# Two-layer trunk: latent attention with window pooling, retention, final norm

A Trainium2 kernel in Tile, and a series of changes to it. Each change is traced through the code, then its result is given.

The kernel holds 512 tokens transposed in SBUF. It runs an attention layer of eight heads with four window-pooling groups, then a retention layer of four heads and a final norm. Each fp32 operand of `mm3` is split into a float32r high part and a remainder, and `mm3` accumulates three TensorE products of these parts in a PSUM bank. ScalarE and VectorE split, scale and evacuate, GpSimd does the powers and some memsets, and DMAs from the sync queue bring most of the weights. All tiles come from tagged slots (`t`, `pt`, `qk`, `V`, `wH`, `raw` and others in SBUF; `mm`, `sc`, `tr` in PSUM), so Tile's dependencies and slot releases order the work. A few matmuls are also pinned with `tc.keep_in_program_order`.

## The inputs

The reference program's inputs, by name, type and shape:

~~~text
x: float32 [1, 512, 1024]
positions: int32 [1, 512]
a_norm_g: float32 [1, 1024]
a_w_in: float32 [1, 1024, 3648]
a_q_norm_g: float32 [1, 384]
a_w_uq: float32 [1, 384, 1536]
a_kv_norm_g: float32 [1, 128]
a_w_ukv: float32 [1, 128, 2048]
a_pool_w: float32 [1, 4, 256, 256]
a_pool_scale: float32 [1, 1024]
a_w_out: float32 [1, 2048, 1024]
r_norm_g: float32 [1, 1024]
r_w_in: float32 [1, 1024, 6144]
r_decay_fwd: float32 [1, 4]
r_decay_bwd: float32 [1, 4]
r_gn_g: float32 [1, 2048]
r_w_out: float32 [1, 2048, 1024]
final_norm_g: float32 [1024]
~~~

## The kernel

This version passes the check below.

~~~python
import math
from contextlib import ExitStack
import numpy as np
import concourse.bass as bass
import concourse.tile as tile
from concourse import mybir
from concourse._compat import with_exitstack
from concourse.masks import make_identity
F32 = mybir.dt.float32
F32R = mybir.dt.float32r
I32 = mybir.dt.int32
AF = mybir.ActivationFunctionType
ALU = mybir.AluOpType
AX = mybir.AxisListType
P = 128
T = 512
DM = 1024
EPS = 1e-6
TWO_PI = 2.0 * math.pi
INV_2PI = 1.0 / TWO_PI
PIECES = (6.28125, 0.0019378662109375, -2.562999725341797e-06, 3.968374073792802e-09)
RND = 12582912.0
PI_LO = 3.1415925
WINDOWS = (2, 4, 8, 16)
PAD = 16
QN, KVN, PSC, RN, GN = 0, 3, 4, 12, 20
NVEC = 36
@with_exitstack
def trunk(ctx: ExitStack, tc: tile.TileContext, x, positions, a_norm_g, a_w_in, a_q_norm_g, a_w_uq,
          a_kv_norm_g, a_w_ukv, a_pool_w, a_pool_scale, a_w_out, r_norm_g, r_w_in, r_decay_fwd,
          r_decay_bwd, r_gn_g, r_w_out, final_norm_g, freqs, edges, out):
    nc = tc.nc
    sb = ctx.enter_context(tc.tile_pool(name="sb", bufs=1))
    ps = ctx.enter_context(tc.tile_pool(name="ps", bufs=1, space=bass.MemoryType.PSUM))
    count = [0]
    BUFS = {"hT": 16, "xT": 8, "y": 8, "V": 8, "qk": 8, "pt": 8, "t": 8, "l1": 16, "g": 2,
            "raw": 3, "wH": 3, "wL": 3, "sm": 24}
    PBUFS = {"mm": 4, "sc": 2, "tr": 2}
    def S(tag, shape=(P, T), dt=F32):
        count[0] += 1
        return sb.tile(list(shape), dt, tag=tag, name=f"{tag}_{count[0]}", bufs=BUFS[tag])
    def C(name, shape, dt=F32):
        return sb.tile(list(shape), dt, tag=name, name=name, bufs=1)
    def PS(tag):
        count[0] += 1
        return ps.tile([P, T], F32, tag=tag, name=f"{tag}_{count[0]}", bufs=PBUFS[tag])
    mm = nc.tensor.matmul
    act = nc.scalar.activation
    V = nc.vector
    G = nc.gpsimd
    def f(ap):
        return ap.bitcast(F32)
    def mm3(pt, lH, lL, rH, rL, st, sp, pin=False):
        i = mm(pt, lhsT=lH, rhs=rH, start=st, stop=False)
        if pin:
            tc.keep_in_program_order(i)
        mm(pt, lhsT=lH, rhs=rL, start=False, stop=False)
        mm(pt, lhsT=lL, rhs=rH, start=False, stop=sp)
    def split(src, tag):
        h = S(tag, dt=F32R)
        l = S(tag, dt=F32R)
        nc.scalar.copy(h, src)
        V.tensor_sub(l, src, f(h))
        return h, l
    def wunit(src, *dims):
        return wsplit(*wload(src, *dims))
    def wload(src, *dims):
        n = int(np.prod(dims))
        names = "abc"[:len(dims)]
        pat = f"p ({' '.join(names)}) -> p {' '.join(names)}"
        kw = dict(zip(names, dims))
        raw = S("raw", (P, 1024))
        rv = raw[:, :n].rearrange(pat, **kw) if len(dims) > 1 else raw[:, :n]
        if isinstance(src, list):
            for i, one in enumerate(src):
                nc.sync.dma_start(rv[:, :, i], one)
        else:
            nc.sync.dma_start(rv, src)
        return raw, n, pat, kw, len(dims)
    def wsplit(raw, n, pat, kw, nd, cuts=1):
        h = S("wH", (P, 1024), F32R)
        l = S("wL", (P, 1024), F32R)
        for i in range(cuts):
            c = slice(i * n // cuts, (i + 1) * n // cuts)
            nc.scalar.copy(h[:, c], raw[:, c])
            V.tensor_sub(l[:, c], raw[:, c], f(h[:, c]))
        if nd > 1:
            return h[:, :n].rearrange(pat, **kw), l[:, :n].rearrange(pat, **kw)
        return h[:, :n], l[:, :n]
    w_in = a_w_in[0]
    vrow0 = S("t")[:8, :P]
    nc.scalar.dma_start(vrow0, a_norm_g.rearrange("o (k p) -> (o k) p", p=P))
    xt = [[None] * 4 for _ in range(4)]
    def load_x(q):
        for i in range(2):
            v = S("l1").rearrange("p (t n) -> p t n", t=2)
            nc.sync.dma_start(v, x[0, i * 256:(i + 1) * 256, q * 256:(q + 1) * 256]
                              .rearrange("(t p) n -> p t n", p=P))
            xt[2 * i][q] = v[:, 0]
            xt[2 * i + 1][q] = v[:, 1]
    def w_load(w, c0):
        return wload(w[:, c0:c0 + P].rearrange("(k p) n -> p k n", p=P), 8, P)
    def w_cols(w, c0):
        return wsplit(*w_load(w, c0))
    first = []
    load_x(0)
    raws = [w_load(w_in, 0)]
    load_x(1)
    raws.append(w_load(w_in, P))
    load_x(2)
    load_x(3)
    raws.append(w_load(w_in, 2 * P))
    fq = C("fq", (P, 4))
    nc.sync.dma_start(fq, freqs)
    posf = C("posf", (P, T))
    posi = S("V", dt=I32)
    nc.sync.dma_start(posi, positions[0].partition_broadcast(P))
    V.tensor_copy(posf, posi)
    ident = C("ident", (P, P))
    make_identity(nc, ident)
    ones = C("ones", (P, P), F32R)
    G.memset(f(ones), 1.0)
    ones_r = ones[:, 0:2]
    mhalf = C("mhalf", (P, 4))
    G.memset(mhalf, -0.5)
    vps = PS("tr")
    nc.tensor.transpose(vps[:, :8], vrow0, ident[:8, :8])
    cols0 = C("cols0", (P, 8))
    V.tensor_copy(cols0, vps[:, :8])
    cols = C("cols", (P, NVEC))
    def col(i):
        return cols[:, i:i + 1]
    def pow_mhalf(sums, scale):
        v = S("sm", (P, 4))
        V.tensor_scalar(out=v, in0=sums, scalar1=scale, scalar2=EPS, op0=ALU.mult, op1=ALU.add)
        r = S("sm", (P, 4))
        G.tensor_tensor(out=r, in0=v, in1=mhalf, op=ALU.pow)
        return r
    def token_sums(sq):
        h, l = split(sq, "t")
        pt = PS("tr")
        for t in range(4):
            tk = slice(t * P, (t + 1) * P)
            i = mm(pt[:, 2 * t:2 * t + 2], lhsT=h[:, tk], rhs=ones_r, start=True, stop=False)
            if t == 0:
                tc.keep_in_program_order(i)
            mm(pt[:, 2 * t:2 * t + 2], lhsT=l[:, tk], rhs=ones_r, start=False, stop=True)
        return pt[:, 0:8].rearrange("p (t o) -> p t o", o=2)[:, :, 0]
    def bcast(r, scale=1.0):
        if scale != 1.0:
            rs = S("sm", (P, 4))
            V.tensor_scalar(out=rs, in0=r, scalar1=scale, scalar2=1.0, op0=ALU.mult, op1=ALU.mult)
            r = rs
        rh = S("sm", (P, 4), F32R)
        V.tensor_copy(rh, r)
        rl = S("sm", (P, 4))
        V.tensor_sub(rl, r, f(rh))
        dh = S("t", dt=F32R)
        dl = S("t", dt=F32R)
        for t in range(4):
            tk = slice(t * P, (t + 1) * P)
            V.tensor_scalar(out=dh[:, tk], in0=ident, scalar1=f(rh)[:, t:t + 1], scalar2=1.0,
                            op0=ALU.mult, op1=ALU.mult)
            act(dl[:, tk], ident, AF.Copy, scale=rl[:, t:t + 1])
        pt = PS("tr")
        tc.keep_in_program_order(mm(pt, lhsT=ones, rhs=dh, start=True, stop=False))
        mm(pt, lhsT=ones, rhs=dl, start=False, stop=True)
        return pt
    later = []
    def tick(n):
        for _ in range(min(n, len(later))):
            later.pop(0)()
    def tables(ci, sgn, tag, work):
        r, k, kh, c, s = S(work), S(work), S(work), S(tag), S(tag)
        def ts(out, a, s1, s2, o0, o1):
            later.append(lambda: V.tensor_scalar(out=out, in0=a, scalar1=s1, scalar2=s2, op0=o0, op1=o1))
        def stt(out, a, sc, b, o1=ALU.add):
            later.append(lambda: V.scalar_tensor_tensor(out=out, in0=a, scalar=sc, in1=b, op0=ALU.mult, op1=o1))
        ts(r, posf, fq[:, ci:ci + 1], 1.0, ALU.mult, ALU.mult)
        ts(k, r, INV_2PI, RND, ALU.mult, ALU.add)
        ts(k, k, RND, 1.0, ALU.subtract, ALU.mult)
        ts(kh, k, 1.0 / 4096.0, RND, ALU.mult, ALU.add)
        ts(kh, kh, RND, 4096.0, ALU.subtract, ALU.mult)
        stt(k, kh, -1.0, k)
        for part in (kh, k):
            for pc in PIECES[:3]:
                stt(r, part, -pc, r)
        stt(k, kh, 1.0, k)
        stt(r, k, -PIECES[3], r)
        ts(k, r, INV_2PI, RND, ALU.mult, ALU.add)
        ts(k, k, RND, 1.0, ALU.subtract, ALU.mult)
        for pc in PIECES:
            stt(r, k, -pc, r)
        ts(r, r, PI_LO, -PI_LO, ALU.min, ALU.max)
        later.append(lambda: act(s, r, AF.Sin, scale=sgn))
        stt(k, r, -1.0, r, ALU.min)
        later.append(lambda: act(c, k, AF.Sin, bias=fq[:, 3:4]))
        return c, s
    hH, hL, xT = [], [], []
    for k in range(8):
        pt = PS(("tr", "tr", "sc", "sc")[k % 4])
        for t in range(4):
            nc.tensor.transpose(pt[:, t * P:(t + 1) * P], xt[t][k // 2][:, (k % 2) * P:(k % 2 + 1) * P], ident)
        h = S("hT", dt=F32R)
        l = S("hT", dt=F32R)
        xk = S("xT")
        act(h, pt, AF.Copy, scale=cols0[:, k:k + 1])
        V.scalar_tensor_tensor(out=l, in0=pt, scalar=cols0[:, k:k + 1], in1=f(h), op0=ALU.mult, op1=ALU.subtract)
        if k % 4 == 3:
            V.tensor_copy(xk, pt)
        else:
            nc.scalar.copy(xk, pt)
        if k % 2 and k < 7:
            first.append(wsplit(*raws[k // 2], cuts=2 if k == 1 else 1))
        hH.append(h)
        hL.append(l)
        xT.append(xk)
    vrow = S("t")[:NVEC, :P]
    for src, at, n in ((a_q_norm_g, QN, 3), (a_kv_norm_g, KVN, 1),
                       (a_pool_scale, PSC, 8), (r_norm_g, RN, 8), (r_gn_g, GN, 16)):
        nc.sync.dma_start(vrow[at:at + n, :], src.rearrange("o (k p) -> (o k) p", p=P))
    edge = C("edge", (P, 64))
    nc.sync.dma_start(edge, edges.partition_broadcast(P))
    dec = C("dec", (P, 8))
    nc.sync.dma_start(dec[:, 0:4], r_decay_fwd[0].partition_broadcast(P))
    nc.sync.dma_start(dec[:, 4:8], r_decay_bwd[0].partition_broadcast(P))
    vps = PS("tr")
    nc.tensor.transpose(vps[:, :NVEC], vrow, ident[:NVEC, :NVEC])
    V.tensor_copy(cols, vps[:, :NVEC])
    def gemm_T(w, c0, nm, evac, hH, hL, ready=None):
        for m in range(nm):
            uH, uL = ready[m] if ready and m < len(ready) else w_cols(w, c0 + m * P)
            pt = PS("mm")
            for k in range(8):
                mm3(pt, uH[:, k], uL[:, k], hH[k], hL[k], k == 0, k == 7)
            evac(m, pt)
            tick(2)
    cq = []
    def keep_R(m, pt):
        c = S("y")
        V.tensor_mul(c, pt, R)
        cq.append(c)
    held = []
    gemm_T(w_in, 0, 3, lambda m, pt: held.append(pt), hH, hL, first)
    ssq = C("ssq", (P, 16))
    for q in range(4):
        for t in range(4):
            junk = S("t")
            act(junk[:, 0:256], xt[t][q], AF.Square, accum_out=ssq[:, 4 * t + q:4 * t + q + 1])
    ss = S("sm", (P, 4))
    V.tensor_reduce(out=ss, in_=ssq.rearrange("p (t q) -> p t q", q=4), axis=AX.X, op=ALU.add)
    R = C("R", (P, T))
    rp = bcast(pow_mhalf(ss, 1.0 / DM))
    nc.scalar.copy(R, rp)
    for m in range(3):
        keep_R(m, held[m])
    gemm_T(w_in, 384, 1, keep_R, hH, hL)
    raw = S("raw", (P, 1024))
    r3 = raw[:, 0:512].rearrange("p (k n) -> p k n", k=8)
    nc.sync.dma_start(r3, w_in[:, 512:576].rearrange("(k p) n -> p k n", p=P))
    u = S("wH", (P, 1024), F32R)
    u3 = u.rearrange("p (k n) -> p k n", k=8)
    nc.scalar.copy(u3[:, :, 0:64], r3)
    V.tensor_sub(u3[:, :, 64:128], r3, f(u3[:, :, 0:64]))
    krp = PS("mm")
    for k in range(8):
        mm(krp, lhsT=u3[:, k], rhs=hH[k], start=k == 0, stop=False)
        mm(krp, lhsT=u3[:, k], rhs=hL[k], start=False, stop=k == 7)
    def rope_rows(pt, c, s):
        raw = S("t")
        sw = S("t")
        t1 = S("t")
        nc.scalar.copy(raw, pt)
        for b in range(4):
            o = b ^ 1
            nc.sync.dma_start(sw[b * 32:(b + 1) * 32], raw[o * 32:(o + 1) * 32])
        V.tensor_mul(t1, raw, c)
        V.tensor_mul(sw, sw, s)
        V.tensor_add(t1, t1, sw)
        return t1
    kr = S("y")
    low = S("t")
    nc.scalar.copy(low[0:64], krp[64:128])
    V.tensor_add(low[0:64], krp[0:64], low[0:64])
    V.tensor_mul(kr[0:64], low[0:64], R[0:64])
    nc.scalar.copy(kr[64:128], kr[0:64])
    def norm_T(cs, n, gcol, scale):
        sq = S("t")
        act(sq, cs[0], AF.Square)
        for c in cs[1:]:
            s2 = S("t")
            act(s2, c, AF.Square)
            V.tensor_add(sq, sq, s2)
        yield
        r = pow_mhalf(token_sums(sq), 1.0 / n)
        yield
        rb = bcast(r, scale)
        H, L = [], []
        for i, c in enumerate(cs):
            t = S("t")
            V.scalar_tensor_tensor(out=t, in0=c, scalar=col(gcol + i), in1=rb, op0=ALU.mult, op1=ALU.mult)
            h, l = split(t, "l1")
            H.append(h)
            L.append(l)
        yield H, L
    GATE = 1600
    def gate(mt):
        res = []
        def ev(m, pt):
            t = S("t")
            V.tensor_mul(t, pt, R)
            g = S("g")
            act(g, t, AF.Silu)
            res.append(g)
        gemm_T(w_in, GATE + mt * P, 1, ev, hH, hL)
        return res[0]
    POOL = 576
    W = T + 2 * PAD
    plu = {}
    def pool_in(gi):
        w = WINDOWS[gi]
        left = w // 2
        right = w - 1 - left
        dd = []
        def pool_ev(m, pt):
            u = S("pt", (P, W))
            G.memset(u[:, 0:PAD], 0.0)
            G.memset(u[:, PAD + T:], 0.0)
            V.tensor_mul(u[:, PAD:PAD + T], pt, R)
            cur, n, step = u, W, 1
            while step < w:
                nx = S("pt", (P, W))
                n -= step
                V.tensor_add(nx[:, 0:n], cur[:, 0:n], cur[:, step:step + n])
                cur = nx
                step *= 2
            at = PAD - left
            V.tensor_mul(cur[:, at:at + left], cur[:, at:at + left], edge[:, gi * 16:gi * 16 + left])
            if right:
                V.tensor_mul(cur[:, at + T - right:at + T], cur[:, at + T - right:at + T],
                             edge[:, gi * 16 + 8:gi * 16 + 8 + right])
            d = S("t")
            V.scalar_tensor_tensor(out=d, in0=cur[:, at:at + T], scalar=1.0 / w, in1=u[:, PAD:PAD + T],
                                   op0=ALU.mult, op1=ALU.subtract)
            dd.append(split(d, "qk"))
        gemm_T(w_in, POOL + gi * 256, 2, pool_ev, hH, hL)
        if gi % 2 == 0:
            plu[0] = wunit(a_pool_w[0, gi:gi + 2].rearrange("g (k p) n -> p (g k) n", p=P), 4, 256)
        return dd
    def pool_out(gi, dd, ytag, gs=None):
        plus = plu[0]
        res = []
        gs = gs or [gate(8 + gi * 2), gate(9 + gi * 2)]
        for m in range(2):
            pt = PS("mm")
            for k in range(2):
                ms = slice(m * P, (m + 1) * P)
                mm3(pt, plus[0][:, (gi % 2) * 2 + k, ms], plus[1][:, (gi % 2) * 2 + k, ms],
                    dd[k][0], dd[k][1], k == 0, k == 1)
            y = S("t")
            V.scalar_tensor_tensor(out=y, in0=pt, scalar=col(PSC + gi * 2 + m), in1=gs[m],
                                   op0=ALU.mult, op1=ALU.mult)
            res.append(split(y, ytag))
        return res
    norms = [norm_T(cq[0:3], 384, QN, 192.0 ** -0.5), norm_T(cq[3:4], 128, KVN, 1.0)]
    for n in norms:
        next(n)
    dd = pool_in(0)
    for n in norms:
        next(n)
    gs = [gate(8)]
    (qnH, qnL), (kvH, kvL) = [next(n) for n in norms]
    kvH, kvL = kvH[0], kvL[0]
    gs.append(gate(9))
    ys = pool_out(0, dd, "y", gs)
    uq = a_w_uq[0].rearrange("(k p) (h c) -> p k h c", p=P, c=192)
    ukv = a_w_ukv[0].rearrange("p (h c) -> p h c", c=256)
    wout = a_w_out[0]
    def w_out_quarter(kq, ys, evac):
        for mp in range(4):
            uH, uL = wunit(wout[kq * 512:(kq + 1) * 512, mp * 256:(mp + 1) * 256]
                           .rearrange("(k p) n -> p k n", p=P), 4, 256)
            for m2 in range(2):
                pt = PS("mm")
                for k in range(4):
                    mm3(pt, uH[:, k, m2 * P:(m2 + 1) * P], uL[:, k, m2 * P:(m2 + 1) * P],
                        ys[k][0], ys[k][1], k == 0, k == 3)
                evac(mp * 2 + m2, pt)
                tick(3)
    def add_xT(m, pt):
        V.tensor_add(xT[m], pt, xT[m])
    def values(g4):
        uH, uL = wunit(ukv[:, g4 * 4:(g4 + 1) * 4, 128:256], 4, P)
        uH = uH.rearrange("p a b -> p (a b)")
        uL = uL.rearrange("p a b -> p (a b)")
        vH, vL = [], []
        for t in range(4):
            pt = PS("mm")
            tk = slice(t * P, (t + 1) * P)
            mm3(pt, kvH[:, tk], kvL[:, tk], uH, uL, True, True)
            h, l = split(pt, "V")
            vH.append(h)
            vL.append(l)
        return vH, vL
    def q_rope(pair):
        uH, uL = wunit([uq[:, :, 2 * pair + i, 128:192] for i in range(2)], 3, 2, 64)
        pt = PS("mm")
        for k in range(3):
            mm3(pt, uH[:, k].rearrange("p a b -> p (a b)"), uL[:, k].rearrange("p a b -> p (a b)"),
                qnH[k], qnL[k], k == 0, k == 2)
        q = rope_rows(pt, CA, SA)
        s0 = S("l1", dt=F32R)
        s1 = S("l1", dt=F32R)
        nc.scalar.copy(s0[0:64], q[0:64])
        V.tensor_sub(s0[64:128], q[0:64], f(s0[0:64]))
        nc.scalar.copy(s1[64:128], q[64:128])
        V.tensor_sub(s1[0:64], q[64:128], f(s1[64:128]))
        return s0, s1
    knu = {}
    def qk_nope(h):
        uH, uL = wunit(uq[:, :, h, 0:128], 3, P)
        pt = PS("mm")
        for k in range(3):
            mm3(pt, uH[:, k], uL[:, k], qnH[k], qnL[k], k == 0, k == 2)
        q = split(pt, "qk")
        if h % 2 == 0:
            knu[0] = wunit(ukv[:, h:h + 2, 0:128], 2, P)
        uH, uL = knu[0]
        pt = PS("mm")
        mm3(pt, uH[:, h % 2], uL[:, h % 2], kvH, kvL, True, True)
        return q, split(pt, "qk")
    def scores(q, k, st):
        es = []
        for t in range(4):
            tk = slice(t * P, (t + 1) * P)
            pt = PS("sc")
            mm3(pt, q[0][:, tk], q[1][:, tk], k[0], k[1], True, False)
            mm(pt, lhsT=st[:, tk], rhs=KH, start=False, stop=False)
            mm(pt, lhsT=st[:, tk], rhs=KL, start=False, stop=True)
            mx = S("sm", (P, 4))
            V.tensor_reduce(out=mx[:, 0:1], in_=pt, axis=AX.X, op=ALU.max, negate=True)
            e = S("t")
            act(e, pt, AF.Exp, bias=mx[:, 0:1], accum_out=mx[:, 1:2])
            V.reciprocal(mx[:, 2:3], mx[:, 1:2])
            if t % 2:
                act(e, e, AF.Copy, scale=mx[:, 2:3])
            else:
                V.tensor_scalar_mul(e, e, mx[:, 2:3])
            es.append(e)
        return es
    def probs_T(es):
        pH, pL = [], []
        for j in range(4):
            pt = PS("tr")
            for t in range(4):
                nc.tensor.transpose(pt[:, t * P:(t + 1) * P], es[t][:, j * P:(j + 1) * P], ident)
            h, l = split(pt, "pt")
            pH.append(h)
            pL.append(l)
        return pH, pL
    def head_out(pp, vv, hc, g):
        pH, pL = pp
        pt = PS("mm")
        cs = slice(hc * P, (hc + 1) * P)
        for j in range(4):
            mm3(pt, vv[0][j][:, cs], vv[1][j][:, cs], pH[j], pL[j], j == 0, j == 3)
        y = S("t")
        V.tensor_mul(y, pt, g)
        return split(y, "y")
    CA, SA = tables(0, fq[:, 2:3], "l1", "V")
    tick(99)
    kq = rope_rows(kr, CA, SA)
    KH, KL = split(kq, "l1")
    ys += pool_out(1, pool_in(1), "y")
    w_out_quarter(2, ys, add_xT)
    vv = values(0)
    st = q_rope(0)
    qk = qk_nope(0)
    ys = []
    prev = None
    for h in range(8):
        es = scores(qk[0], qk[1], st[h % 2])
        if prev is not None:
            ys.append(head_out(*prev))
        if h == 4:
            vv = values(1)
        if h < 7:
            qk = qk_nope(h + 1)
        g = gate(h)
        if h == 4:
            w_out_quarter(0, ys, add_xT)
            ys = []
        if h % 2 == 0 and h < 6:
            nst = q_rope(h // 2 + 1)
        if h % 2 == 1:
            st = nst
        prev = (probs_T(es), vv, h % 4, g)
    dd2 = pool_in(2)
    ys.append(head_out(*prev))
    ys2 = pool_out(2, dd2, "V") + pool_out(3, pool_in(3), "V")
    cosr, sinr = tables(1, 1.0, "l1", "qk")
    w_out_quarter(1, ys, add_xT)
    tick(99)
    na = S("sm", (P, 8))
    V.scalar_tensor_tensor(out=na, in0=dec, scalar=-1.0, in1=dec, op0=ALU.mult, op1=ALU.min)
    ex = S("sm", (P, 8))
    act(ex, na, AF.Exp)
    den = S("sm", (P, 8))
    V.tensor_scalar(out=den, in0=ex, scalar1=2.0, scalar2=1.0, op0=ALU.add, op1=ALU.mult)
    V.reciprocal(den, den)
    z = S("sm", (P, 8))
    V.tensor_mul(z, ex, den)
    z2 = S("sm", (P, 8))
    V.tensor_mul(z2, z, z)
    acc8 = S("sm", (P, 8))
    V.tensor_scalar(out=acc8, in0=z2, scalar1=1.0 / 19, scalar2=1.0 / 17, op0=ALU.mult, op1=ALU.add)
    for n in range(15, 0, -2):
        V.tensor_mul(acc8, acc8, z2)
        V.tensor_scalar(out=acc8, in0=acc8, scalar1=1.0 / n, scalar2=1.0, op0=ALU.add, op1=ALU.mult)
    V.tensor_mul(acc8, acc8, z)
    lg = C("lg", (P, 8))
    V.tensor_scalar(out=lg, in0=dec, scalar1=0.0, scalar2=1.0, op0=ALU.min, op1=ALU.mult)
    V.scalar_tensor_tensor(out=lg, in0=acc8, scalar=-2.0, in1=lg, op0=ALU.mult, op1=ALU.add)
    nlb = C("nlb", (P, 8))
    V.tensor_scalar(out=nlb, in0=lg, scalar1=-1.0, scalar2=1.0, op0=ALU.mult, op1=ALU.mult)
    idx = S("l1")
    idi = S("t", dt=I32)
    G.iota(idi, pattern=[[1, T]], base=0, channel_multiplier=-1)
    G.tensor_copy(idx, idi)
    h2H, h2L = [None] * 8, [None] * 8
    sqs = S("l1")
    def close_layer(m, pt):
        V.tensor_add(xT[m], pt, xT[m])
        h = S("hT", dt=F32R)
        l = S("hT", dt=F32R)
        act(h, xT[m], AF.Copy, scale=col(RN + m))
        V.scalar_tensor_tensor(out=l, in0=xT[m], scalar=col(RN + m), in1=f(h), op0=ALU.mult, op1=ALU.subtract)
        h2H[m], h2L[m] = h, l
    w_out_quarter(3, ys2, close_layer)
    def decay(h):
        ds = []
        for j in range(4):
            d = S("t")
            V.tensor_scalar(out=d, in0=idx, scalar1=-float(j * P), scalar2=1.0, op0=ALU.add, op1=ALU.mult)
            b = S("t")
            V.tensor_scalar(out=b, in0=d, scalar1=nlb[:, 4 + h:5 + h], scalar2=1.0, op0=ALU.mult, op1=ALU.mult)
            V.scalar_tensor_tensor(out=b, in0=d, scalar=lg[:, h:h + 1], in1=b, op0=ALU.mult, op1=ALU.min)
            dj = S("l1")
            act(dj, b, AF.Exp)
            ds.append(dj)
        return ds
    wr = r_w_in[0]
    wo = r_w_out[0]
    acc = [[None] * 2 for _ in range(4)]
    def init_acc():
        for hf in range(2):
            pts = [PS(tag) for tag in ("tr", "tr", "sc", "sc")]
            for t in range(4):
                for k in range(4):
                    nc.tensor.transpose(pts[t][:, k * P:(k + 1) * P], xT[hf * 4 + k][:, t * P:(t + 1) * P], ident)
            for t in range(4):
                a = S("xT")
                nc.scalar.copy(a, pts[t])
                acc[t][hf] = a
    def qk_gemm(c0, n=2):
        pts = []
        gemm_T(wr, c0, n, lambda m, pt: pts.append(pt), h2H, h2L)
        return pts
    def rope_pair(pts):
        a, b, c, d = S("t"), S("t"), S("t"), S("t")
        V.tensor_mul(a, pts[0], cosr)
        V.tensor_mul(c, pts[0], sinr)
        V.tensor_mul(b, pts[1], sinr)
        V.tensor_mul(d, pts[1], cosr)
        V.tensor_sub(a, a, b)
        V.tensor_add(c, c, d)
        return split(a, "qk"), split(c, "qk")
    def r_values(h):
        pts = [PS("mm") for _ in range(4)]
        for kp in range(4):
            uH, uL = wunit(wr[kp * 256:(kp + 1) * 256, 2048 + h * T:2048 + (h + 1) * T]
                           .rearrange("(k p) n -> p k n", p=P), 2, T)
            for k2 in range(2):
                k = kp * 2 + k2
                for t in range(4):
                    tk = slice(t * P, (t + 1) * P)
                    mm3(pts[t], h2H[k][:, tk], h2L[k][:, tk], uH[:, k2], uL[:, k2], k == 0, k == 7)
        vH, vL = [], []
        for t in range(4):
            v = S("t")
            sm = S("sm", (P, 4))
            act(v, pts[t], AF.Copy, scale=r2[:, t:t + 1], accum_out=sm[:, 0:1])
            V.tensor_scalar(out=sm[:, 1:2], in0=sm[:, 0:1], scalar1=-1.0 / T, scalar2=1.0, op0=ALU.mult, op1=ALU.mult)
            hh = S("V", dt=F32R)
            ll = S("V", dt=F32R)
            act(hh, v, AF.Identity, bias=sm[:, 1:2])
            V.scalar_tensor_tensor(out=ll, in0=v, scalar=sm[:, 1:2], in1=f(hh), op0=ALU.add, op1=ALU.subtract)
            vH.append(hh)
            vL.append(ll)
        return vH, vL
    def r_scores(q, k, ds):
        sH, sL = [], []
        for j in range(4):
            tk = slice(j * P, (j + 1) * P)
            pt = PS("sc")
            for i in range(2):
                mm3(pt, k[i][0][:, tk], k[i][1][:, tk], q[i][0], q[i][1], i == 0, i == 1, pin=i == 0 and j == 0)
            s = S("t")
            V.scalar_tensor_tensor(out=s, in0=pt, scalar=0.0625, in1=ds[j], op0=ALU.mult, op1=ALU.mult)
            a, b = split(s, "pt")
            sH.append(a)
            sL.append(b)
        return sH, sL
    def r_gates(h, m0=0, n=4):
        gs = []
        def ev(m, pt):
            t = S("t")
            V.tensor_mul(t, pt, R)
            g = S("l1")
            act(g, t, AF.Silu)
            gs.append(g)
        gemm_T(wr, 4096 + h * T + m0 * P, n, ev, h2H, h2L)
        return gs
    def r_head_out(h, vv, ss, gs, ytag):
        ys = []
        sq = None
        for m in range(4):
            ms = slice(m * P, (m + 1) * P)
            pt = PS("mm")
            for j in range(4):
                mm3(pt, vv[0][j][:, ms], vv[1][j][:, ms], ss[0][j], ss[1][j], j == 0, j == 3)
            t = S("t")
            act(t, pt, AF.Square)
            if sq is None:
                sq = t
            else:
                V.tensor_add(sq, sq, t)
            y = S("t")
            V.scalar_tensor_tensor(out=y, in0=pt, scalar=col(GN + h * 4 + m), in1=gs[m], op0=ALU.mult, op1=ALU.mult)
            ys.append(split(y, ytag))
        return ys, sq
    def r_out(h, ys, sq, last=False):
        rs = None
        for hf in range(2):
            us = [wunit(wo[h * T + i * 256:h * T + (i + 1) * 256, hf * T:(hf + 1) * T]
                        .rearrange("(k p) n -> p k n", p=P), 2, T) for i in range(2)]
            for t in range(4):
                tk = slice(t * P, (t + 1) * P)
                n = 2 if last and hf == 1 and t == 3 else 1
                for c in range(n):
                    cs = slice(c * T // n, (c + 1) * T // n)
                    pt = PS("mm")
                    for k in range(4):
                        mm3(pt[:, :T // n], ys[k][0][:, tk], ys[k][1][:, tk], us[k // 2][0][:, k % 2, cs],
                            us[k // 2][1][:, k % 2, cs], k == 0, k == 3)
                    if rs is None:
                        rs = pow_mhalf(token_sums(sq), 1.0 / T)
                    a = acc[t][hf][:, cs]
                    V.scalar_tensor_tensor(out=a, in0=pt[:, :T // n], scalar=rs[:, t:t + 1], in1=a,
                                           op0=ALU.mult, op1=ALU.add)
                    if last:
                        finish(t, hf, c, n)
    fsum = C("fsum", (P, 12))
    gF = []
    scaled = {}
    mean = {}
    def finish(t, hf, c, n):
        cs = slice(c * T // n, (c + 1) * T // n)
        a = acc[t][hf][:, cs]
        junk = S("t")
        at = 8 + c if n > 1 else hf * 4 + t
        act(junk[:, cs], a, AF.Square, accum_out=fsum[:, at:at + 1])
        if c == 0:
            scaled[t, hf] = S("t")
        V.tensor_mul(scaled[t, hf][:, cs], a, gF[hf][:, cs])
        if hf == 0:
            mean[t] = S("sm", (P, 4))
            V.tensor_scalar(out=mean[t][:, 0:1], in0=fsum[:, at:at + 1], scalar1=1.0 / DM, scalar2=EPS,
                            op0=ALU.mult, op1=ALU.add)
            return
        V.scalar_tensor_tensor(out=mean[t][:, 0:1], in0=fsum[:, at:at + 1], scalar=1.0 / DM, in1=mean[t][:, 0:1],
                               op0=ALU.mult, op1=ALU.add)
        if c == n - 1:
            scale_out(t)
    def scale_out(t):
        s1 = mean[t]
        G.tensor_tensor(out=s1[:, 2:3], in0=s1[:, 0:1], in1=mhalf[:, 0:1], op=ALU.pow)
        for i in range(2):
            b = scaled[t, i]
            if t < 3:
                G.tensor_scalar(out=b, in0=b, scalar1=s1[:, 2:3], scalar2=1.0, op0=ALU.mult, op1=ALU.mult)
            elif i == 0:
                V.tensor_scalar_mul(b, b, s1[:, 2:3])
            else:
                act(b, b, AF.Copy, scale=s1[:, 2:3])
            nc.sync.dma_start(out[0, t * P:(t + 1) * P, i * T:(i + 1) * T], b)
    pend = None
    for h in range(4):
        if h == 0:
            pq = qk_gemm(0, 1)
            act(sqs, xT[0], AF.Square)
            for m in range(1, 8):
                t = S("t")
                act(t, xT[m], AF.Square)
                V.tensor_add(sqs, sqs, t)
            pq += qk_gemm(P, 1)
            r2 = pow_mhalf(token_sums(sqs), 1.0 / DM)
            pk = qk_gemm(1024, 1)
            rp = bcast(r2)
            nc.scalar.copy(R, rp)
            V.tensor_mul(cosr, cosr, R)
            V.tensor_mul(sinr, sinr, R)
        else:
            pq = qk_gemm(h * 256)
            pk = qk_gemm(1024 + h * 256, 1)
        q = rope_pair(pq)
        k = rope_pair(pk + qk_gemm(1024 + h * 256 + P, 1))
        ds = decay(h)
        if h == 0:
            init_acc()
        if pend is not None and h < 3:
            r_out(*pend)
        if h == 0:
            gs = r_gates(h, 0, 2)
        vv = r_values(h)
        ss = r_scores(q, k, ds)
        gs = gs + r_gates(h, 2, 2) if h == 0 else r_gates(h)
        ys, sq = r_head_out(h, vv, ss, gs, "y" if h < 3 else "hT")
        if h == 3:
            for i in range(2):
                gt = S("l1")
                nc.scalar.dma_start(gt, final_norm_g[i * T:(i + 1) * T].partition_broadcast(P))
                gF.append(gt)
            r_out(*pend)
            r_out(h, ys, sq, last=True)
        pend = (h, ys, sq)
_INS = ['x', 'positions', 'a_norm_g', 'a_w_in', 'a_q_norm_g', 'a_w_uq', 'a_kv_norm_g', 'a_w_ukv',
        'a_pool_w', 'a_pool_scale', 'a_w_out', 'r_norm_g', 'r_w_in', 'r_decay_fwd', 'r_decay_bwd',
        'r_gn_g', 'r_w_out', 'final_norm_g']
def _constants():
    def inv(dim):
        e = (np.arange(0, dim, 2, dtype=np.float32) / np.float32(dim)).astype(np.float64)
        return (np.float32(1.0) / np.power(10000.0, e).astype(np.float32)).astype(np.float32)
    p = np.arange(P)
    freqs = np.stack([inv(64)[p % 32], inv(256)[p], np.where(p % 64 < 32, -1.0, 1.0),
                      np.full(P, math.pi / 2)], axis=1).astype(np.float32)
    edges = np.ones((4, 2, 8), np.float32)
    for g, w in enumerate(WINDOWS):
        left = w // 2
        right = w - 1 - left
        for i in range(left):
            edges[g, 0, i] = w / (i + right + 1)
        for i in range(right):
            edges[g, 1, i] = w / (left + right - i)
    return freqs, edges.reshape(64)
def kernel(**inputs):
    import concourse.bacc as _bacc
    from concourse.bass_utils import run_bass_kernel_spmd as _run
    nc = _bacc.Bacc("TRN2", target_bir_lowering=False, num_devices=1)
    arrays, args = {}, []
    given = {n: np.ascontiguousarray(inputs[n]) for n in _INS}
    given['freqs'], given['edges'] = _constants()
    for name, a in given.items():
        arrays[f"in_{name}_dram"] = a
        args.append(nc.dram_tensor(f"in_{name}_dram", a.shape, mybir.dt.from_np(a.dtype), kind="ExternalInput").ap())
    args.append(nc.dram_tensor("out_0_dram", (1, T, DM), F32, kind="ExternalOutput").ap())
    with tile.TileContext(nc) as tc:
        trunk(tc, *args)
    r = _run(nc, [arrays], core_ids=[0])
    return r.results[0]["out_0_dram"]
~~~

## The check

Each version is built for the chip and then run in the instruction-level simulator with its race detector on. The run must end, and the outputs must be finite and agree with the reference within bounds. A version can fail by a data race (a PSUM bank conflict among them), a semaphore race, a deadlock, NaN or inf, wrong values, a read of memory that it has not written, or a refusal by the build. The simulator fills memory that was never written with NaN and refuses most reads of bytes that still belong to an earlier tile. Tile gives a tile its slot at its first write; tiles of one tag take their slots in the order in which the code first writes them, while other ready work may be reordered; a deadlock over slots is found when the kernel is built.

## Change 1, to the kernel above

~~~diff
--- before.py
+++ after.py
@@ -495,9 +495,8 @@
         if h % 2 == 1:
             st = nst
         prev = (probs_T(es), vv, h % 4, g)
-    dd2 = pool_in(2)
     ys.append(head_out(*prev))
-    ys2 = pool_out(2, dd2, "V") + pool_out(3, pool_in(3), "V")
+    ys2 = pool_out(2, pool_in(2), "V") + pool_out(3, pool_in(3), "V")
     cosr, sinr = tables(1, 1.0, "l1", "qk")
     w_out_quarter(1, ys, add_xT)
     tick(99)
~~~

The change removes the early call of `pool_in(2)` and makes it, inside the arguments of `pool_out(2, ...)`, after the last `head_out(*prev)` has been written. Two things are to be checked: whether the first writes of the `pt` and `qk` tiles in `pool_in(2)` can always get slots in the new order, and whether `plu[0]` and the `V` slots are still right for `pool_out(2, ...)` and `pool_out(3, ...)`.

The last trip stores `prev = (probs_T(es), vv, h % 4, g)`. `probs_T` fills all 8 `pt` slots, and `head_out` is their last reader. `ys.append(head_out(*prev))` now stands before `pool_in(2)` and needs nothing from it, so its matmuls run and release the eight slots. With w = 8, `pool_in(2)` writes `u` and three `nx` in each of two trips, 8 `pt` tiles in all. Its two `split(d, "qk")` take 4 of 8 `qk` slots. The other 4 belong to head 7's `q` and `k`, whose reader `scores` is written earlier. Every first write gets a slot.

Python evaluates the argument `pool_in(2)` before the body of `pool_out`, so `plu[0]` holds the weights of groups 2 and 3 when `plus = plu[0]` runs. `pool_in(3)` skips the `gi % 2 == 0` branch, and `(gi % 2) * 2 + k` picks 0, 1 and then 2, 3 of that unit. The 8 `V` tiles of `values(1)` have the same `head_out` as last reader. The two `pool_out` calls write 4 `V` tiles each, which is 8 in 8 slots.

Verdict: it passes the check.

Result: the version passed the check.

## Change 2, to the kernel above

~~~diff
--- before.py
+++ after.py
@@ -604,7 +604,7 @@
             tk = slice(j * P, (j + 1) * P)
             pt = PS("sc")
             for i in range(2):
-                mm3(pt, k[i][0][:, tk], k[i][1][:, tk], q[i][0], q[i][1], i == 0, i == 1, pin=i == 0 and j == 0)
+                mm3(pt, k[i][0][:, tk], k[i][1][:, tk], q[i][0], q[i][1], i == 0, i == 1)
             s = S("t")
             V.scalar_tensor_tensor(out=s, in0=pt, scalar=0.0625, in1=ds[j], op0=ALU.mult, op1=ALU.mult)
             a, b = split(s, "pt")
@@ -646,45 +646,34 @@
                         .rearrange("(k p) n -> p k n", p=P), 2, T) for i in range(2)]
             for t in range(4):
                 tk = slice(t * P, (t + 1) * P)
-                n = 2 if last and hf == 1 and t == 3 else 1
-                for c in range(n):
-                    cs = slice(c * T // n, (c + 1) * T // n)
-                    pt = PS("mm")
-                    for k in range(4):
-                        mm3(pt[:, :T // n], ys[k][0][:, tk], ys[k][1][:, tk], us[k // 2][0][:, k % 2, cs],
-                            us[k // 2][1][:, k % 2, cs], k == 0, k == 3)
-                    if rs is None:
-                        rs = pow_mhalf(token_sums(sq), 1.0 / T)
-                    a = acc[t][hf][:, cs]
-                    V.scalar_tensor_tensor(out=a, in0=pt[:, :T // n], scalar=rs[:, t:t + 1], in1=a,
-                                           op0=ALU.mult, op1=ALU.add)
-                    if last:
-                        finish(t, hf, c, n)
-    fsum = C("fsum", (P, 12))
+                pt = PS("mm")
+                for k in range(4):
+                    mm3(pt, ys[k][0][:, tk], ys[k][1][:, tk], us[k // 2][0][:, k % 2], us[k // 2][1][:, k % 2],
+                        k == 0, k == 3)
+                if rs is None:
+                    rs = pow_mhalf(token_sums(sq), 1.0 / T)
+                a = acc[t][hf]
+                V.scalar_tensor_tensor(out=a, in0=pt, scalar=rs[:, t:t + 1], in1=a, op0=ALU.mult, op1=ALU.add)
+                if last:
+                    finish(t, hf)
+    fsum = C("fsum", (P, 8))
     gF = []
     scaled = {}
-    mean = {}
-    def finish(t, hf, c, n):
-        cs = slice(c * T // n, (c + 1) * T // n)
-        a = acc[t][hf][:, cs]
+    def finish(t, hf):
+        a = acc[t][hf]
         junk = S("t")
-        at = 8 + c if n > 1 else hf * 4 + t
-        act(junk[:, cs], a, AF.Square, accum_out=fsum[:, at:at + 1])
-        if c == 0:
-            scaled[t, hf] = S("t")
-        V.tensor_mul(scaled[t, hf][:, cs], a, gF[hf][:, cs])
+        act(junk, a, AF.Square, accum_out=fsum[:, hf * 4 + t:hf * 4 + t + 1])
+        ag = S("t")
+        V.tensor_mul(ag, a, gF[hf])
+        scaled[t, hf] = ag
         if hf == 0:
-            mean[t] = S("sm", (P, 4))
-            V.tensor_scalar(out=mean[t][:, 0:1], in0=fsum[:, at:at + 1], scalar1=1.0 / DM, scalar2=EPS,
-                            op0=ALU.mult, op1=ALU.add)
             return
-        V.scalar_tensor_tensor(out=mean[t][:, 0:1], in0=fsum[:, at:at + 1], scalar=1.0 / DM, in1=mean[t][:, 0:1],
-                               op0=ALU.mult, op1=ALU.add)
-        if c == n - 1:
-            scale_out(t)
+        scale_out(t)
     def scale_out(t):
-        s1 = mean[t]
-        G.tensor_tensor(out=s1[:, 2:3], in0=s1[:, 0:1], in1=mhalf[:, 0:1], op=ALU.pow)
+        s1 = S("sm", (P, 4))
+        V.tensor_add(s1[:, 0:1], fsum[:, t:t + 1], fsum[:, 4 + t:5 + t])
+        V.tensor_scalar(out=s1[:, 1:2], in0=s1[:, 0:1], scalar1=1.0 / DM, scalar2=EPS, op0=ALU.mult, op1=ALU.add)
+        G.tensor_tensor(out=s1[:, 2:3], in0=s1[:, 1:2], in1=mhalf[:, 0:1], op=ALU.pow)
         for i in range(2):
             b = scaled[t, i]
             if t < 3:
~~~

The change unpins the first matmul of `r_scores`, computes the last output block in one piece, and forms the final mean square in `scale_out` from an eight-column `fsum`. Two things are to be checked: whether slots can be granted without deadlock when the `r_scores` matmuls may be reordered, and whether the `t` slots suffice for the `scaled` tiles held until `scale_out`.

After `init_acc`, only `r_scores` takes the two `sc` banks, and it does so in code order. A score matmul moved forward therefore occupies a bank that no other pending work asks for. Its evacuation `s` queues for a `t` slot behind the four `v` of `r_values`. Those need `mm` banks, weights and 8 `V` slots. The previous head's `r_head_out`, or the attention layer before head 0, frees the `V` slots, and also the 8 `pt` slots that `split(s, "pt")` fills. None of this waits for the current scores. If the scores move back, the `r_gates` call written after them may hold `mm` banks, which scores never use, and its `t` tiles are first written after every `s`. No circle of slots forms.

`finish` writes `junk` and `ag` and keeps only `ag`, so four stay after `hf` = 0. In trip t of `hf` = 1, 4 − t of those, the new `ag` and `junk` are live, at most 6 of 8 slots. `scale_out(t)` follows at once. It reads `fsum` columns t and 4 + t, both written, and its two stores free `scaled[t, 0]` and `scaled[t, 1]` without any later tile.

Verdict: it passes the check.

Result: the version passed the check.

## Change 3, on top of change 2

~~~diff
--- before.py
+++ after.py
@@ -50,10 +50,8 @@
     G = nc.gpsimd
     def f(ap):
         return ap.bitcast(F32)
-    def mm3(pt, lH, lL, rH, rL, st, sp, pin=False):
-        i = mm(pt, lhsT=lH, rhs=rH, start=st, stop=False)
-        if pin:
-            tc.keep_in_program_order(i)
+    def mm3(pt, lH, lL, rH, rL, st, sp):
+        mm(pt, lhsT=lH, rhs=rH, start=st, stop=False)
         mm(pt, lhsT=lH, rhs=rL, start=False, stop=False)
         mm(pt, lhsT=lL, rhs=rH, start=False, stop=sp)
     def split(src, tag):
@@ -90,26 +88,18 @@
     w_in = a_w_in[0]
     vrow0 = S("t")[:8, :P]
     nc.scalar.dma_start(vrow0, a_norm_g.rearrange("o (k p) -> (o k) p", p=P))
-    xt = [[None] * 4 for _ in range(4)]
-    def load_x(q):
-        for i in range(2):
-            v = S("l1").rearrange("p (t n) -> p t n", t=2)
-            nc.sync.dma_start(v, x[0, i * 256:(i + 1) * 256, q * 256:(q + 1) * 256]
-                              .rearrange("(t p) n -> p t n", p=P))
-            xt[2 * i][q] = v[:, 0]
-            xt[2 * i + 1][q] = v[:, 1]
-    def w_load(w, c0):
-        return wload(w[:, c0:c0 + P].rearrange("(k p) n -> p k n", p=P), 8, P)
+    xt = [[None] * 2 for _ in range(4)]
+    def load_x(hf):
+        for t in range(4):
+            xt[t][hf] = S("l1")
+            nc.sync.dma_start(
+                xt[t][hf], x[0, t * P:(t + 1) * P, hf * T:(hf + 1) * T])
     def w_cols(w, c0):
-        return wsplit(*w_load(w, c0))
+        return wunit(w[:, c0:c0 + P].rearrange("(k p) n -> p k n", p=P), 8, P)
+    load_x(0)
+    raw0 = wload(w_in[:, 0:P].rearrange("(k p) n -> p k n", p=P), 8, P)
     first = []
-    load_x(0)
-    raws = [w_load(w_in, 0)]
     load_x(1)
-    raws.append(w_load(w_in, P))
-    load_x(2)
-    load_x(3)
-    raws.append(w_load(w_in, 2 * P))
     fq = C("fq", (P, 4))
     nc.sync.dma_start(fq, freqs)
     posf = C("posf", (P, T))
@@ -118,9 +108,10 @@
     V.tensor_copy(posf, posi)
     ident = C("ident", (P, P))
     make_identity(nc, ident)
-    ones = C("ones", (P, P), F32R)
-    G.memset(f(ones), 1.0)
-    ones_r = ones[:, 0:2]
+    ones = C("ones", (P, P))
+    G.memset(ones, 1.0)
+    ones_r = C("ones_r", (P, 2), F32R)
+    V.tensor_copy(ones_r, ones[:, 0:2])
     mhalf = C("mhalf", (P, 4))
     G.memset(mhalf, -0.5)
     vps = PS("tr")
@@ -147,24 +138,15 @@
             mm(pt[:, 2 * t:2 * t + 2], lhsT=l[:, tk], rhs=ones_r, start=False, stop=True)
         return pt[:, 0:8].rearrange("p (t o) -> p t o", o=2)[:, :, 0]
     def bcast(r, scale=1.0):
-        if scale != 1.0:
-            rs = S("sm", (P, 4))
-            V.tensor_scalar(out=rs, in0=r, scalar1=scale, scalar2=1.0, op0=ALU.mult, op1=ALU.mult)
-            r = rs
-        rh = S("sm", (P, 4), F32R)
-        V.tensor_copy(rh, r)
-        rl = S("sm", (P, 4))
-        V.tensor_sub(rl, r, f(rh))
-        dh = S("t", dt=F32R)
-        dl = S("t", dt=F32R)
-        for t in range(4):
-            tk = slice(t * P, (t + 1) * P)
-            V.tensor_scalar(out=dh[:, tk], in0=ident, scalar1=f(rh)[:, t:t + 1], scalar2=1.0,
-                            op0=ALU.mult, op1=ALU.mult)
-            act(dl[:, tk], ident, AF.Copy, scale=rl[:, t:t + 1])
+        dg = S("t")
+        for t in range(4):
+            V.tensor_scalar(out=dg[:, t * P:(t + 1) * P], in0=ident, scalar1=r[:, t:t + 1],
+                            scalar2=scale, op0=ALU.mult, op1=ALU.mult)
         pt = PS("tr")
-        tc.keep_in_program_order(mm(pt, lhsT=ones, rhs=dh, start=True, stop=False))
-        mm(pt, lhsT=ones, rhs=dl, start=False, stop=True)
+        for t in range(4):
+            i = mm(pt[:, t * P:(t + 1) * P], lhsT=ones, rhs=dg[:, t * P:(t + 1) * P], start=True, stop=True)
+            if t == 0:
+                tc.keep_in_program_order(i)
         return pt
     later = []
     def tick(n):
@@ -200,7 +182,7 @@
     for k in range(8):
         pt = PS(("tr", "tr", "sc", "sc")[k % 4])
         for t in range(4):
-            nc.tensor.transpose(pt[:, t * P:(t + 1) * P], xt[t][k // 2][:, (k % 2) * P:(k % 2 + 1) * P], ident)
+            nc.tensor.transpose(pt[:, t * P:(t + 1) * P], xt[t][k // 4][:, (k % 4) * P:(k % 4 + 1) * P], ident)
         h = S("hT", dt=F32R)
         l = S("hT", dt=F32R)
         xk = S("xT")
@@ -210,8 +192,10 @@
             V.tensor_copy(xk, pt)
         else:
             nc.scalar.copy(xk, pt)
-        if k % 2 and k < 7:
-            first.append(wsplit(*raws[k // 2], cuts=2 if k == 1 else 1))
+        if k == 1:
+            first.append(wsplit(*raw0, cuts=2))
+        if k == 3 or k == 5:
+            first.append(w_cols(w_in, len(first) * P))
         hH.append(h)
         hL.append(l)
         xT.append(xk)
@@ -242,13 +226,13 @@
         cq.append(c)
     held = []
     gemm_T(w_in, 0, 3, lambda m, pt: held.append(pt), hH, hL, first)
-    ssq = C("ssq", (P, 16))
-    for q in range(4):
+    ssq = S("sm", (P, 8))
+    for hf in range(2):
         for t in range(4):
             junk = S("t")
-            act(junk[:, 0:256], xt[t][q], AF.Square, accum_out=ssq[:, 4 * t + q:4 * t + q + 1])
+            act(junk, xt[t][hf], AF.Square, accum_out=ssq[:, hf * 4 + t:hf * 4 + t + 1])
     ss = S("sm", (P, 4))
-    V.tensor_reduce(out=ss, in_=ssq.rearrange("p (t q) -> p t q", q=4), axis=AX.X, op=ALU.add)
+    V.tensor_add(ss, ssq[:, 0:4], ssq[:, 4:8])
     R = C("R", (P, T))
     rp = bcast(pow_mhalf(ss, 1.0 / DM))
     nc.scalar.copy(R, rp)
@@ -256,16 +240,14 @@
         keep_R(m, held[m])
     gemm_T(w_in, 384, 1, keep_R, hH, hL)
     raw = S("raw", (P, 1024))
-    r3 = raw[:, 0:512].rearrange("p (k n) -> p k n", k=8)
-    nc.sync.dma_start(r3, w_in[:, 512:576].rearrange("(k p) n -> p k n", p=P))
-    u = S("wH", (P, 1024), F32R)
-    u3 = u.rearrange("p (k n) -> p k n", k=8)
-    nc.scalar.copy(u3[:, :, 0:64], r3)
-    V.tensor_sub(u3[:, :, 64:128], r3, f(u3[:, :, 0:64]))
+    r3 = raw.rearrange("p (k n) -> p k n", k=8)
+    src = w_in[:, 512:576].rearrange("(k p) n -> p k n", p=P)
+    nc.sync.dma_start(r3[:, :, 0:64], src)
+    nc.sync.dma_start(r3[:, :, 64:128], src)
+    uH, uL = wsplit(raw, 1024, "p (a b) -> p a b", dict(a=8, b=P), 2)
     krp = PS("mm")
     for k in range(8):
-        mm(krp, lhsT=u3[:, k], rhs=hH[k], start=k == 0, stop=False)
-        mm(krp, lhsT=u3[:, k], rhs=hL[k], start=False, stop=k == 7)
+        mm3(krp, uH[:, k], uL[:, k], hH[k], hL[k], k == 0, k == 7)
     def rope_rows(pt, c, s):
         raw = S("t")
         sw = S("t")
@@ -495,9 +477,8 @@
         if h % 2 == 1:
             st = nst
         prev = (probs_T(es), vv, h % 4, g)
-    dd2 = pool_in(2)
     ys.append(head_out(*prev))
-    ys2 = pool_out(2, dd2, "V") + pool_out(3, pool_in(3), "V")
+    ys2 = pool_out(2, pool_in(2), "V") + pool_out(3, pool_in(3), "V")
     cosr, sinr = tables(1, 1.0, "l1", "qk")
     w_out_quarter(1, ys, add_xT)
     tick(99)
~~~

The change reworks the `x` and weight loads, `bcast`, the sum of squares and the `krp` weights, and moves `pool_in(2)` after `head_out(*prev)`. Two things are to be checked: whether adding `krp[64:128]` to `krp[0:64]` gives the rotary key exactly once with the new weight layout, and whether the four `start=True` matmuls of `bcast` leave every column slice of `pt` correct.

Two DMAs place the same 64 columns, `w_in[:, 512:576]`, in `r3[:, :, 0:64]` and `r3[:, :, 64:128]`. `wsplit` divides this doubled unit into `uH` and `uL`, and `mm3` accumulates high and low weight parts over 8 values of `k`. Rows of `krp` are columns of the weights, so rows 0 to 63 hold the complete key product and rows 64 to 127 hold it again. The lines that follow still run `nc.scalar.copy(low[0:64], krp[64:128])` and `V.tensor_add(low[0:64], krp[0:64], low[0:64])`. The sum counts the key twice, so `kr` is 2 times its value in both halves.

`rope_rows` is linear, so `KH` and `KL` carry the factor 2. `scores` adds their product with `st` to the other logits before `AF.Exp`, so the softmax of all eight heads, and then the output, is wrong.

`bcast` holds. Its four matmuls write disjoint 128-column slices of one bank, and none accumulates later. The Trainium skill's page "PSUM — Partial Sum Buffer" states that a group's first matmul clears written bits, not data.

Verdict: it gives wrong values.

Result: the version gave wrong values.

~~~text
output 0 (1, 512, 1024): relative error 6.766e-01 (under 2e-2 is asked for); farthest at (0, 376, 660): 0.5028762221336365 for -3.6949656009674072
~~~
